# A change to a kernel

A Trainium2 kernel in raw Bass. Each change is traced through the code before it is run; then its result is given, and at the end why.

## The inputs

From the reference program:

~~~python
D_MODEL = 1024
BATCH = 1
SEQ = 1024
DEPTH = 1
HEAD_DIM = 64
D_MIX = D_MODEL
D_ATTN = D_MIX // 2
D_SGU = D_MIX - D_ATTN
N_ATTN_HEADS = D_ATTN // HEAD_DIM
N_SGU_GROUPS = D_SGU // HEAD_DIM
SGU_GROUP_DIM = D_SGU // N_SGU_GROUPS
D_IN_PROJ = 3 * D_ATTN + 2 * D_SGU
DILATED_BRANCHES = ((128, 1), (512, 4), (2048, 16))
SGU_CHUNK = 128
D_FF = 4 * D_MODEL
N_REL_BUCKETS = 32
REL_MAX_DISTANCE = 1024
RMS_EPS = 1e-6
LN_EPS = 1e-5
NEG_INF = -1e30
N_HEADS = 8
N_KV_HEADS = 2
ATTN_WIDTH = N_HEADS * HEAD_DIM
CONV_CH = D_MODEL - ATTN_WIDTH
N_IDX_HEADS = 8
IDX_DIM = 64
TOPK_MAX = 256
CONV_K = 31
D_FF_2 = 4 * D_MODEL
ROPE_THETA = 500000.0
Q_BLOCK = 128
EPS = 1e-6
SPLITS = (ATTN_WIDTH, N_KV_HEADS * HEAD_DIM, N_KV_HEADS * HEAD_DIM,
          N_IDX_HEADS * IDX_DIM, IDX_DIM, N_IDX_HEADS, 2 * CONV_CH)
D_IN = ATTN_WIDTH + 4 * N_KV_HEADS * HEAD_DIM // 2 + N_IDX_HEADS * IDX_DIM + IDX_DIM + N_IDX_HEADS + 2 * CONV_CH
_drawn_inputs = setup_inputs
def setup_inputs(seed=0):
    out = dict(first_inputs(seed))
    for name, value in second_inputs(seed + 1).items():
        if name != "x":
            out[name + "_2"] = value
    return out
def setup_inputs(seed=0):
    import zlib
    import numpy as np
    out = dict(_drawn_inputs(seed))
    spreads = {}
    factors = {'sgu_ln_b': 5.699,
     'b_ada_2': 6.038,
     'g_mix_2': 8.0,
     'conv_b_2': 56.694,
     'conv_norm_g_2': 44.689,
     'conv_norm_b_2': 64.0,
     'g_mlp_2': 8.0,
     'g_final_2': 8.408}
    for name, (base, spread) in spreads.items():
        noise = np.random.default_rng([zlib.crc32(name.encode()), seed]).standard_normal(out[name].shape)
        drawn = base * np.exp(spread * noise) if base else spread * noise
        out[name] = __import__('jax').numpy.asarray(drawn.astype(out[name].dtype))
    for name, factor in factors.items():
        out[name] = (out[name] * factor).astype(out[name].dtype)
    return out
~~~

## The kernel

This version passes the check below. Parts that the changes do not touch are left out, as marked.

~~~python
from contextlib import ExitStack
import numpy as np
import concourse.bass as bass
from concourse import mybir
F32 = mybir.dt.float32
F32R = mybir.dt.float32r
U32 = mybir.dt.uint32
U8 = mybir.dt.uint8
I32 = mybir.dt.int32
ACT = mybir.ActivationFunctionType
ALU = mybir.AluOpType
AX = mybir.AxisListType
P = 128
S = 1024
D = 1024
KT_N = D // P
HALF = 512
NT = S // P
DH = 64
HEADS = 8
ATT = HEADS * DH
# ... lines 22 to 39 left out
IN1, N_IN1 = 0, 20
OUT1 = IN1 + N_IN1
FFN1 = OUT1 + 8
# ... lines 43 to 61 left out
A_RAW = A_SMALL + 2560
A_WHI = A_RAW + 8192
A_WLO = A_WHI + 8192
A_XT = A_WLO + 8192
A_XH = A_XT + 32768
A_XL = A_XH + 32768
A_R = A_XL + 32768
# ... lines 69 to 95 left out
    def __init__(self, sem, n=0):
        self.sem, self.n = sem, n
# ... lines 98 to 104 left out
def build(nc, slabs, ada, xT, vecs, lnrow, sgu_wT, rel_bias, positions, consts, hot, outT, dbg=None):
    ctx = ExitStack()
    def at(name, shape, off, dt=F32):
        return nc.alloc_sbuf_tensor_at(name, shape, dt, offset=off)
    def sem(name):
        return ctx.enter_context(nc.semaphore(name))
    vec = at("vec", [P, N_VEC], A_VEC)
    cst = at("cst", [P, N_CONST], A_CONST)
    ident, swap, ones, flip = (cst[:, n * P:(n + 1) * P] for n in range(4))
# ... lines 114 to 121 left out
    whi = [at(f"whi{b}", [P, KT_N, P], A_WHI + 4096 * b, F32R) for b in range(2)]
    wlo = [at(f"wlo{b}", [P, KT_N, P], A_WLO + 4096 * b, F32R) for b in range(2)]
    XT = at("XT", [P, KT_N, S], A_XT)
    XH = at("XH", [P, KT_N, S], A_XH, F32R)
# ... lines 126 to 136 left out
    QT = at("QT", [P, 4, S], A_R)
    KT = at("KT", [P, 4, S], A_R + 16384)
    NAT = at("NAT", [P, 2, NT, ATT], A_R + 32768)
    TT = [at(f"TT{b}", [P, S], A_XT + 4096 * b) for b in range(2)]
    BIAS = [at(f"BIAS{b}", [P, 1920], A_XT + 8192 + 7680 * b) for b in range(2)]
    TAB = at("TAB", [P, N_TABLE], A_XL + 0)
    HOT = at("HOT", [P, N_TABLE], A_XL + 4 * N_TABLE)
    LNG = at("LNG", [P, 2, ATT], A_XT + 23552)
    SGW = at("SGW", [P, SGU_G, P], A_XT + 27648)
    A_V = A_R + 49152
    VV = at("VV", [P, 2 * NT, ATT], A_V)
    JUNK1 = at("JUNK1", [P, S], A_V + 8 * NT * ATT, mybir.dt.bfloat16)
# ... lines 149 to 156 stand in the diff
    OL = [at(f"OL{b}", [P, S], A_XL + 8192 + 4096 * b) for b in range(2)]
    VONE = [at(f"VONE{b}", [P, 2 * NT, P], A_R + 32768 + 8192 * b) for b in range(2)]
    ATTN = [KT[:, 1, :]] + [QT[:, k, :] for k in range(1, 4)]
    UH = at("UH", [P, KT_N, S], A_R, F32R)
    UL = at("UL", [P, KT_N, S], A_R + 32768, F32R)
    RELU = at("RELU", [P, S], A_R + 65536)
# ... lines 163 to 180 left out
    ANG = [at(f"ANG{b}", [P, S], A_XH + 4096 * b) for b in range(2)]
    TURN, ROUND = at("TURN", [P, S], A_XH + 8192), at("ROUND", [P, S], A_XH + 12288)
    POSI = at("POSI", [P, S], A_XH + 16384, I32)
    M2 = [at(f"M2_{r}", [P, 4, S], A_XH + 16384 * r, F32R) for r in range(2)]
    KS2 = [at(f"KS2_{r}", [P, S], A_COS + 4096 * r, F32R) for r in range(2)]
    KL2 = [at(f"KL2_{r}", [P, S], at_r, F32R) for r, at_r in enumerate((A_COS + 8192, A_XL + 24576))]
# ... lines 187 to 189 left out
    BAND = [at(f"BAND{b}", [P, PHASES * BLOCKS, CB], at_b) for b, at_b in enumerate((A_R + 24576, A_R + 29184, A_R + 33792, A_WHI, A_WLO))]
    VO2 = [at(f"VO2_{r}", [P, NT, P], at_r) for r, at_r in enumerate((A_R + 40960, A_R + 20480))]
# ... lines 192 to 201 left out
    o = A_XT
# ... lines 203 to 213 left out
    assert o <= A_XH
    MASKR = at("MASKR", [P, 3 * P], A_SIG, F32R)
    MK = [at(f"MK{b}", [P, S], at_b, F32R) for b, at_b in enumerate((A_R + 16384, A_SIG))]
    G = [nc.alloc_psum_tensor(f"G{b}", [P, 2, HALF], F32) for b in range(2)]
    TP = [nc.alloc_psum_tensor(f"TP{b}", [P, 2, HALF], F32) for b in range(2)]
    x_spill = nc.dram_tensor("x_spill", [D, S], F32, kind="Internal").ap()
    tab_spill = nc.dram_tensor("tab_spill", [HEADS * N_TABLE], F32, kind="Internal").ap()
# ... lines 221 to 249 left out
    hi_ready, lo_ready = sem("hi_ready"), sem("lo_ready")
    slab_done = sem("slab_done")
# ... lines 252 to 255 left out
    bias_loaded = [sem(f"bias_loaded{b}") for b in range(2)]
    x_hi, x_split = sem("x_hi"), sem("x_split")
    turned_in, turned, turn_out = sem("turned_in"), sem("turned"), sem("turn_out")
    sq_ready, sq_used = sem("sq_ready"), sem("sq_used")
    stat_ready, var_ready, root_ready = sem("stat_ready"), sem("var_ready"), sem("root_ready")
    diag_ready, spread_ready, hf_ready = sem("diag_ready"), sem("spread_ready"), sem("hf_ready")
# ... lines 262 to 268 stand in the diff
    st_ready, st_taken, pt_ready, pt_used = sem("st_ready"), sem("st_taken"), sem("pt_ready"), sem("pt_used")
    sums_out = sem("sums_out")
    inverse_ready, att_scaled = sem("inverse_ready"), sem("att_scaled")
    least_scores, least_taken, shift_ready = sem("least_scores"), sem("least_taken"), sem("shift_ready")
    s2_ready, p2_ready, p2_used = sem("s2_ready"), sem("p2_ready"), sem("p2_used")
    sums2_out, inverse2_ready, att2_scaled = sem("sums2_out"), sem("inverse2_ready"), sem("att2_scaled")
# ... lines 275 to 305 left out
    Gf, TPf = [flat(t) for t in G], [flat(t) for t in TP]
    UNITS2 = [(i, r) for i in range(NT) for r in ((0, 1) if i < NT - 1 else (1, 0))]
    STEPS = [(u, c) for u, (i, r) in enumerate(UNITS2) for c in range(i + 1)]
    last_step = [max(n for n, (v, _) in enumerate(STEPS) if v == u) for u in range(len(UNITS2))]
# ... lines 310 to 340 left out
    def halves(h):
        a, b = slice(0, DH), slice(DH, P)
        return (b, a) if h % 2 else (a, b)
# ... lines 344 to 346 left out
    def near_window(t):
        return min(max(P * t - DH, 0), S - 2 * P)
    def near_keys(back, t):
        return back[:, S - P * (t + 1):S - P * t]
    def far_keys(back, tile):
        c, a = divmod(tile, 2)
        first = S - 1 - c - 4 * (P * a + P - 1)
        return back[:, first:first + 4 * P - 3:4]
    by_class = lambda t: t.rearrange("p (u c) -> p c u", c=4)
    def near_queries(q, t):
        u0 = near_window(t) // 4
        return q.rearrange("p (c u) -> p c u", c=4)[:, :, u0:u0 + DH]
    def guard_out(p):
        return G[p % 2] if p < GUARD_EARLY else TP[0]
    def strip(h, d):
        s_ = STRIP[h % 2][:, 0, :] if d < 4 else STRIP[h % 2][:, 1, :]
        if d < 4:
            offs = [near_window(t) - P * t + P for t in (2 * d, 2 * d + 1)]
            dims = [[offs[1] - offs[0], 2], [1, 4], [4, DH]]
# ... lines 366 to 388 left out
    def _(sp):
# ... lines 390 to 400 left out
        def next_slab(g):
            sp.wait_ge(lo_ready, g - 1)
            load(g, g % 2)
        def load_pairs(first, end):
            with sp.Fori(first, end) as t:
                for j in range(2):
                    sp.wait_ge(lo_ready, t * 2 + (1 + j))
# ... lines 408 to 417 left out
        def to_channels(j, g):
# ... lines 419 to 422 left out
            for at_p in range(PHASES):
                p = PHASES - 1 - at_p
                sp.dma_start(YC[CB * g:CB * (g + 1), j, p * S // PHASES:(p + 1) * S // PHASES],
                             XP[j % 2][CB * at_p:CB * (at_p + 1), g, 0:S // PHASES]).then_inc(conv_out, 16)
# ... lines 427 to 443 left out
    def _(pool):
# ... lines 445 to 449 left out
        pool.dma_start(tab_spill.rearrange("(h n) -> h n", h=HEADS), TAB[0:HEADS, :]).then_inc(tab_stored, 16)
# ... lines 451 to 459 left out
        pool.dma_start(SGW[:, :, :], sgu_wT.rearrange("p (g t) -> p g t", g=SGU_G)).then_inc(sgu_loaded, 16)
        for r in range(2):
            pool.dma_start(LNG[:, r, :], lnrow[r:r + 1, :].broadcast_to([P, ATT])).then_inc(sgu_loaded, 16)
        load_bias(0)
        load_bias(1)
        pool.wait_ge(gated, SGU_G)
# ... lines 466 to 477 stand in the diff
            pool.wait_ge(values_ready, min(h + 3, HEADS))
            if h:
                pool.wait_ge(att_scaled, h)
            pool.tensor_tensor(ATTN[h // 2][own, :], OL[h % 2][own, :], ATTN[h // 2][own, :], ALU.mult).then_inc(att_scaled, 1)
        def head_values(h):
            if h >= 2:
                pool.wait_ge(pt_used, NT * (h - 1))
            if h >= 3:
                pool.wait_ge(att_scaled, h - 2)
            pool.tensor_copy(VONE[h % 2][:, :, h % 2 * DH:(h % 2 + 1) * DH],
                             VV[:, :, h * DH:(h + 1) * DH]).then_inc(values_ready, 1)
        pool.wait_ge(ones_set, 2)
        pool.wait_ge(turned, 20)
        pool.wait_ge(turn_out, 16)
        for b in range(2):
# ... lines 493 to 503 stand in the diff
                load_bias(h + 2)
            if h >= 2:
                head_values(h)
                scale_head(h - 2)
            if 2 <= h + 1 < HEADS:
                pool.wait_ge(st_taken, NT * h)
                load_strips(h + 1)
        scale_head(HEADS - 2)
        scale_head(HEADS - 1)
# ... lines 513 to 531 left out
        with pool.Fori(0, 22) as t:
            for b in range(2):
                pool.wait_ge(ada_loaded[b], t * 16 + 16)
                pool.tensor_tensor(ADA[b][:, :, :], ADA[b][:, :, :],
                                   silc[:, :].unsqueeze(2).broadcast_to([P, KT_N, P]), ALU.mult).then_inc(ada_prod, 1)
                pool.wait_ge(ada_red, t * 2 + (1 + b))
                ada_load(t * 2 + (2 + b), b)
        pool.wait_ge(slab_done, 1 + IN2 - 8)
        pool.dma_start(POSI[:, :], positions.broadcast_to([P, S])).then_inc(pos_loaded, 16)
        for b in range(2):
            pool.wait_ge(ada_loaded[b], 16 * 23)
            pool.tensor_tensor(ADA[b][:, :, :], ADA[b][:, :, :],
                               silc[:, :].unsqueeze(2).broadcast_to([P, KT_N, P]), ALU.mult).then_inc(ada_prod, 1)
            pool.wait_ge(ada_red, 45 + b)
            ada_load(46 + b, b)
        for b in range(2):
            pool.wait_ge(ada_loaded[b], 16 * 24)
            pool.tensor_tensor(ADA[b][:, :, :], ADA[b][:, :, :],
                               silc[:, :].unsqueeze(2).broadcast_to([P, KT_N, P]), ALU.mult).then_inc(ada_prod, 1)
        pool.wait_ge(spilled, 16)
        pool.wait_ge(slab_done, 1 + IN2)
# ... lines 553 to 565 left out
        pool.dma_start(KI[DH:P, :], KI[0:DH, :]).then_inc(ki_doubled, 16)
        for n, i in enumerate(range(TOPK_TILE, NT)):
            pool.wait_ge(idx_added, HEADS * (n + 1))
# ... lines 569 to 571 left out
        pool.wait_ge(idx_scores, HEADS * NQ)
        for r in range(2):
            pool.memset(VO2[r][:, :, DH:P], 1.0).then_inc(ones2_set, 1)
# ... lines 575 to 581 left out
        def scale_unit(u):
            i, r = UNITS2[u]
            pool.wait_ge(inverse2_ready, u + 1)
            for odd in range(2):
                if u or odd:
                    pool.wait_ge(att2_scaled, 2 * u + odd)
                by_head = lambda t: t[0:DH, :].rearrange("p (j q) -> p j q", j=4)[:, odd::2, :]
                own = slice(odd * DH, (odd + 1) * DH)
                pool.tensor_tensor(QT2[own, 2 * r:2 * r + 2, i * P:(i + 1) * P], by_head(OL2[u % 2]), by_head(INV[u % 2]),
# ... lines 591 to 609 left out
    def _(act):
# ... lines 611 to 614 left out
        def hi(g, b, h):
            act.wait_ge(raw_loaded[b], h * 16 + 16)
            if not (isinstance(g, int) and g < 2):
                act.wait_ge(slab_done, g)
            act.activation(whi[b][:, :, :].rearrange("p k n -> p (k n)"), raw[b][:, :], ACT.Copy).then_inc(hi_ready, 1)
        def hi_next(g, b, h):
            hi(g + 1, 1 - b, h + (1 if b else 0))
# ... lines 622 to 638 left out
        hi(0, 0, 0)
        hi(1, 1, 0)
# ... lines 641 to 643 left out
        for q in range(PHASES):
            of_q = slice(CB * q, CB * (q + 1))
            act.activation(eye[of_q, :], ident[of_q, of_q], ACT.Copy).then_inc(eye_ready, 1)
            for g in range(PHASES):
                act.activation(phase_b[of_q, 4 * g:4 * g + 4], vec[CB * g:CB * (g + 1), VCOL["conv_b"]:VCOL["conv_b"] + 4],
                               ACT.Copy).then_inc(eye_ready, 1)
        act.activation(silc[:, :], vec[:, VCOL["c"]:VCOL["c"] + 8], ACT.Silu).then_inc(silc_ready, 1)
        splits(KT_N, 0)
        def to_qk(dst, scale, off):
            def body(m, g, b, h):
                hi_next(g, b, h)
                act.wait_ge(slab_done, g + 2)
                act.activation(dst[:, bass.ds(m + (-off), 1), :].rearrange("p a t -> p (a t)")
                               if not isinstance(m, int) else dst[:, m - off, :],
                               Gf[b], ACT.Copy, scale=scale).then_inc(psum_free[b], 1)
            return body
        def to_tt(func, n0):
            def body(m, g, b, h):
                if isinstance(m, int) and m == n0:
                    hi(g + 2, b, h + 1)
                elif not (isinstance(m, int) and m == n0 + 1):
                    hi_next(g, b, h)
                act.wait_ge(slab_done, g + 2)
# ... lines 667 to 672 left out
        for m in range(4):
            g = IN1 + S_Q1 + m
            hi_next(g, g % 2, g // 2)
            act.wait_ge(slab_done, g + 2)
            act.activation(QT[:, m, :], Gf[g % 2], ACT.Copy, scale=DH ** -0.5).then_inc(psum_free[g % 2], 1)
            if m == 2:
                norm_root()
# ... lines 680 to 693 stand in the diff
            act.activation(QR[m % 2][:, :].rearrange("p (t c) -> p t c", c=P)[:, :, ::-1],
                           QT[:, m, :].rearrange("p (t c) -> p t c", c=P), ACT.Copy, scale=-1.0).then_inc(rounded, 1)
        def operands(h):
            own = halves(h)[0]
            if h < 2:
# ... lines 699 to 707 stand in the diff
                act.wait_ge(row_loaded[h % 2], 64 * (h // 2))
            act.activation(ROW8[h % 2][0:NT, :].rearrange("i (c v) -> i c v", c=4),
                           TP[0][0:NT, 0, 0:P].rearrange("i (v c) -> i c v", c=4), ACT.Copy).then_inc(row_made, 1)
        def sums_copy(h):
            act.wait_ge(pt_used, NT * (h + 1))
            if h >= 2:
                act.wait_ge(att_scaled, h - 1)
            for b in range(2):
                act.activation(OL[h % 2][:, b * HALF:(b + 1) * HALF], TP[1][:, b, :], ACT.Copy).then_inc(sums_out, 1)
        def inverse(h):
            own, other = halves(h)
            act.wait_ge(sums_out, 2 * h + 2)
# ... lines 720 to 725 stand in the diff
            operands(0)
            guard_row(0)
            operands(1)
            round_pair(1)
            for n in range(NT * HEADS):
                h, d = divmod(n, NT)
                if d == 4 and h + 1 < HEADS:
                    guard_row(h + 1)
                act.wait_ge(st_taken, n + 1)
# ... lines 735 to 742 stand in the diff
                    sums_copy(h - 1)
                if d == 3 and h:
# ... lines 745 to 750 stand in the diff
            act.wait_ge(guard_scores, 6 * NT)
            act.wait_ge(att_scaled, 2 * k + 2)
            act.activation(XH[:, k, :], ATTN[k], ACT.Copy).then_inc(x_hi, 1)
        def turned_hi(k0, n, base):
            for k in range(n):
                act.wait_ge(turned, base + k + 1)
                act.activation(XH[:, k0 + k, :], TPf[(base + k) % 2], ACT.Copy).then_inc(x_hi, 1)
        act.wait_ge(slab_done, 1 + OUT1)
# ... lines 759 to 761 left out
        for k in range(2, 4):
            act.wait_ge(st_ready, NT * HEADS)
            attended(k)
        def out_squares(g0, src):
            for m in range(8):
                g = g0 + m
                if m:
                    hi_next(g, g % 2, g // 2)
                    square(m - 1, src, taken(g - 1))
            square(7, src, taken(g))
        out_squares(OUT1, ACC)
        hi_next(FFN1, FFN1 % 2, FFN1 // 2)
# ... lines 774 to 778 left out
        def first_slab(m):
            g = FFN1 + m
            hi(g + 2, g % 2, g // 2 + 1)
            act.wait_ge(slab_done, g + 2)
# ... lines 783 to 787 left out
        def ffn(g0, which):
            def group(grp, last=False):
                for m in range(16):
# ... lines 791 to 793 left out
                    if start and m == (0 if which else 4):
                        hi(g + 2, b, h + 1)
                    elif not (start and m < (2 if which else 6)):
                        hi(grp * 16 + (g + 1), 1 - b, h + (1 if b else 0))
                    if m < 8:
# ... lines 799 to 805 left out
                        else:
                            act.wait_ge(slab_done, grp * 16 + (g + 2))
# ... lines 808 to 810 left out
                        act.activation(UH[:, m, :], (USQ if which else RELU)[:, :], ACT.Copy).then_inc(u_hi, 1)
# ... lines 812 to 819 left out
            if which == 0:
                hi_next(IN2, IN2 % 2, IN2 // 2)
# ... lines 822 to 824 left out
        act.wait_ge(slab_done, 1 + IN2)
# ... lines 826 to 838 left out
        def step(m, func=ACT.Copy, scale=1.0, dst=None, waits=()):
            g = IN2 + m
            if m == 0:
                hi(g + 2, g % 2, g // 2 + 1)
            act.wait_ge(slab_done, g + 2)
# ... lines 844 to 847 left out
            if 0 < m < N_IN2 - 2:
                hi(g + 2, g % 2, g // 2 + 1)
# ... lines 850 to 853 left out
        for i in range(TOPK_TILE, NT):
            for h in range(HEADS):
# ... lines 856 to 858 left out
                act.activation(T2[n % 2][:, 0:P * (i + 1)], Gf[n % 2][:, 0:P * (i + 1)], ACT.Relu,
                               scale=DH ** -0.5).then_inc(idx_relu, 1)
                n += 1
        act.wait_ge(idx_added, HEADS * NQ)
# ... lines 863 to 880 left out
        EARLY = 2 * P
        def query_high(r, cols):
            own = halves(r)[0]
            act.activation(M2[r][own, :, cols], QT2[own, :, cols], ACT.Copy).then_inc(stack_hi, 1)
        count_signs(bits_beside[4])
        for m in range(5, N_IN2):
            if m < S_CONV:
                step(m, dst=T2[m % 2][:, :], scale=-DH ** -0.5 if m < S_K else 1.0, waits=[(roped, m - 1)])
# ... lines 889 to 895 left out
            if m == 12:
                act.wait_ge(roped, 10)
                for r in range(2):
                    for at_p in halves(r):
                        act.activation(KS2[r][at_p, :], KT2[halves(r)[0], :], ACT.Copy).then_inc(stack_hi, 1)
                act.activation(UNIT[:, :], ident, ACT.Copy).then_inc(consts_ready, 1)
                act.activation(MINUS[:, :], ones, ACT.Copy, scale=-1.0).then_inc(consts_ready, 1)
        act.wait_ge(slab_done, 1 + OUT2)
# ... lines 904 to 907 left out
        act.activation(MASKR[:, :], MASK01[:, :], ACT.Copy).then_inc(consts_ready, 1)
# ... lines 909 to 917 left out
        def sums_inverse(u):
# ... lines 919 to 921 left out
            act.activation(OL2[u % 2][:, :], TP[1][:, u % 2, :], ACT.Copy).then_inc(sums2_out, 1)
            act.wait_ge(sums2_out, u + 1)
            act.activation(OL2[u % 2][DH:P, :], OL2[u % 2][DH:P, :], ACT.Ln).then_inc(act_seq, 1)
            aseq.n += 1
            aseq.wait(act)
            act.activation(INV[u % 2][0:DH, :], OL2[u % 2][DH:P, :], ACT.Exp, scale=-1.0).then_inc(inverse2_ready, 1)
        def shift(u):
# ... lines 929 to 933 left out
            for j in range(4):
                act.activation(diagonal(u)[:, j, :], ident, ACT.Copy, scale=least_col[:, 4 * u + j:4 * u + j + 1]).then_inc(shift_ready, 1)
# ... lines 936 to 940 left out
        for n in range(len(STEPS)):
# ... lines 942 to 944 left out
            act.activation(PT2[n % 4][:, :], G[0][:, n % 2, :], ACT.Exp, scale=-1.0).then_inc(p2_ready, 1)
# ... lines 946 to 954 left out
            if n == FIRST_STEP + CONV_STEPS + 2:
                act.wait_ge(conv_used, PE_GROUPS)
                hi(OUT2, OUT2 % 2, OUT2 // 2)
            if n == FIRST_STEP + CONV_STEPS + 3:
                hi(OUT2 + 1, (OUT2 + 1) % 2, (OUT2 + 1) // 2)
# ... lines 960 to 966 left out
        for j in range(4):
# ... lines 968 to 974 left out
            act.activation(XH[:, 4 + j, :].rearrange("p (n q) -> p n q", q=PHASES), in_time(HC[j % 2][:, :]), ACT.Copy).then_inc(x_hi, 1)
        act.wait_ge(att2_scaled, 2 * len(UNITS2))
        for k in range(4):
            act.activation(XH[:, k, :], QT2[:, k, :], ACT.Copy).then_inc(x_hi, 1)
        out_squares(OUT2, XT)
        hi_next(FFN2, FFN2 % 2, FFN2 // 2)
# ... lines 981 to 985 left out
    def _(pe):
        t_sq, t_stat, t_sqr = Tally(sq_used), Tally(stat_ready), Tally(sq_ready)
        t_diag, t_spread = Tally(diag_ready), Tally(spread_ready)
        def product(g, b, h, xh, xl, fresh=None, base=0, before_last=None, order=range(KT_N)):
            pe.wait_ge(lo_ready, g + 1)
            pe.wait_ge(psum_free[b], h + 1)
            for at_k, k in enumerate(order):
                if fresh is not None:
                    pe.wait_ge(fresh, base + at_k + 1)
                if before_last and at_k == KT_N - 1:
                    before_last()
                for n, (w, x) in enumerate(((whi, xh), (whi, xl), (wlo, xh))):
                    for half in range(2):
                        last = pe.matmul(G[b][:, half, :], w[b][:, k, :], x[:, k, half * HALF:(half + 1) * HALF],
# ... lines 1000 to 1006 stand in the diff
                if step < KT_N:
                    pe.wait_ge(fresh, base + step + 1)
                for one, at_k in ((g, step), (g + 1, step - PAIR_LAG)):
# ... lines 1010 to 1015 stand in the diff
                                             start=(at_k == 0 and n == 0), stop=(at_k == KT_N - 1 and n == 2))
                    if at_k == KT_N - 1:
                        last.then_inc(slab_done, 1)
        def fill(n, g):
            pe.wait_ge(lo_ready, g + 1)
            pe.wait_ge(psum_free[g % 2], g // 2 + 1)
            for _ in range(n):
                pe.matmul(G[g % 2][:, 1, :], whi[g % 2][:, 0, :], whi[g % 2][:, 0:4, :], start=True, stop=True)
# ... lines 1024 to 1026 left out
        def columns(src, out, first, last):
            for t in range(NT):
                ins = pe.matmul(out[:, 0, t:t + 1], src[:, t * P:(t + 1) * P], ones[:, 0:1], start=(first and t == 0), stop=last,
# ... lines 1030 to 1042 left out
        def norm_spread(dg):
            t_diag.wait(pe, 1)
            for half in range(2):
                last = pe.matmul(TP[0][:, half, :], ones, dg[:, half * 4:half * 4 + 4, :].rearrange("p t n -> p (t n)"),
# ... lines 1047 to 1055 left out
        for c in range(N_TABLE // HALF):
            last = pe.matmul((G[0], G[1], TP[0])[c // 2][0:HEADS, c % 2, :], RB[0:33, :], HOT[0:33, c * HALF:(c + 1) * HALF],
# ... lines 1058 to 1080 left out
        for m in range(13, 17):
# ... lines 1082 to 1086 left out
            for g in (2 * m - 26, 2 * m - 25):
                if g >= 2:
                    pe.wait_ge(gated, g - 1)
                pe.matmul(TP[g % 2][:, 0, :], SGW[:, g, :], NAT[:, 1, :, g * DH:(g + 1) * DH],
# ... lines 1091 to 1093 left out
        def turn_values(j):
            g = IN1 + S_V1 + j
            pe.wait_ge(psum_free[g % 2], g // 2 + 2)
            for which, keys in ((1, near_keys), (0, far_keys)):
                par = 1 - which
                pe.wait_ge(turn_out, 8 + 2 * j + par - 1)
                for t in range(NT):
                    src = keys(TT[g % 2], t)
# ... lines 1102 to 1117 left out
        def guard(p):
            h, i = divmod(p, NT)
            own = halves(h)[0]
# ... lines 1121 to 1130 left out
            for _ in range(2 if p < NT else 1):
                for half in range(2):
                    last = pe.matmul(guard_out(p)[:, half, :], QR[h // 2 % 2][own, i * P:(i + 1) * P],
                                     KR[h // 2 % 2][own, half * HALF:(half + 1) * HALF], start=True, stop=True)
            last.then_inc(guard_scores, 1)
        def guard_row(h):
            pe.wait_ge(guard_taken, NT * (h + 1))
            pe.matmul(TP[0][0:NT, 0, 0:P], nega[:, NT * (h % 2):NT * (h % 2 + 1)], flip, start=True, stop=True).then_inc(row_ready, 1)
# ... lines 1139 to 1159 stand in the diff
            pe.wait_ge(pt_ready, n + 1)
            if d == 0:
                pe.wait_ge(values_ready, h + 1)
                pe.wait_ge(ones_set, 4)
            if d < 2 and h:
                pe.wait_ge(sums_out, 2 * h - 1 + d)
            for j in range(2):
                p = PT[n % 4][:, j * 2 * P:(j + 1) * 2 * P]
                for b in range(2):
                    if d < 4:
                        t = 2 * d + j
                        u0 = near_window(t) // 4
                        lo_u, hi_u = max(u0, b * P), min(u0 + DH, (b + 1) * P)
                        if lo_u < hi_u:
                            last = pe.matmul(by_class(TP[1][:, b, :])[:, :, lo_u - b * P:hi_u - b * P], VONE[h % 2][:, NT + t, :],
# ... lines 1175 to 1181 left out
        def dilated_attention():
# ... lines 1183 to 1197 left out
            for n in range(NT * HEADS + PV_BEHIND):
                p = n + GUARD_AHEAD
                if n < NT * HEADS:
                    scores_by_key(n)
                if p % NT == 0 and p <= NT * HEADS:
# ... lines 1203 to 1205 left out
                if p < NT * HEADS:
                    guard(p)
        dilated_attention()
        product_pair(OUT1, XH, XL, x_split, 8, order=(4, 5, 6, 7, 0, 1, 2, 3))
        slabs_of(pe, OUT1, 2, 8, x1)
        norm(FFN1, 22)
        def ffn(g0, which, xbase):
            def ada_sum(grp, a):
                pe.wait_ge(ada_red, grp * 12 + (a + 1))
                col = grp * 12 + a
                pe.matmul(TP[1][:, 1, col:col + 1] if isinstance(col, int) else TP[1][:, 1, bass.ds(col, 1)], RED[a % 2][:, :], ones[:, 0:1],
# ... lines 1217 to 1262 left out
        for m in range(5):
# ... lines 1264 to 1270 left out
            if m == 1:
                for t in range(NT):
                    last = pe.transpose(TP[1][:, 0, t * 8:t * 8 + 8], T2[0][DH:DH + 8, t * P:(t + 1) * P],
                                        ident[DH:DH + 8, DH:DH + 8])
# ... lines 1275 to 1280 left out
        for i in range(TOPK_TILE, NT):
            for h in range(HEADS):
                at_p = slice((h % 2) * DH, (h % 2 + 1) * DH)
                if n >= 2:
                    pe.wait_ge(idx_relu, n - 1)
                for c in range(0, i + 1, 4):
                    cw = min(4, i + 1 - c) * P
                    last = pe.matmul(G[n % 2][:, c // 4, 0:cw], QI[at_p, h // 2, i * P:(i + 1) * P],
                                     KI[at_p, c * P:c * P + cw], start=True, stop=True)
# ... lines 1290 to 1335 left out
        def scores_by_key2(n):
            u, c = STEPS[n]
            i, r = UNITS2[u]
            tile, keys = slice(i * P, (i + 1) * P), slice(c * P, (c + 1) * P)
# ... lines 1340 to 1343 left out
            mask = MASKR[:, (i and P) + c * P:(i and P) + (c + 1) * P] if i < TOPK_TILE else MK[i % 2][:, keys]
            out = G[0][:, n % 2, :]
            pe.matmul(out, KS2[r][:, keys], M2[r][:, :, tile], start=True, stop=False)
            pe.matmul(out, KL2[r][:, keys], M2[r][:, :, tile], start=False, stop=False)
            pe.matmul(out, MINUS[:, :], diagonal(u)[:, :, :], start=False, stop=False)
            pe.matmul(out, mask, UNIT[:, :].unsqueeze(1).broadcast_to([P, 4, P]), start=False, stop=True).then_inc(s2_ready, 1)
# ... lines 1350 to 1361 left out
        def conv_means():
# ... lines 1363 to 1365 left out
            for half in range(2):
                for j in range(4):
                    last = pe.matmul(TP[0][:, half, :], ones, YC[:, j, half * HALF:(half + 1) * HALF],
                                     start=(j == 0), stop=(j == 3))
            last.then_inc(conv_mean, 1)
        def sparse_attention():
# ... lines 1372 to 1382 left out
            for n in range(len(STEPS) + PV_BEHIND):
# ... lines 1384 to 1395 left out
                if n == STAT_AT:
                    norm_stat(4, SSQ2, G[1])
# ... lines 1398 to 1406 left out
    def _(dve):
# ... lines 1408 to 1416 left out
        for n, s in enumerate((slab_done, psum_free[0], psum_free[1], usq_ready, mod_col, mod_col)):
            dve.memset(keep[:, n:n + 1], 0).then_inc(s, 1)
        def lo(g, b):
            dve.wait_ge(hi_ready, g + 1)
            dve.tensor_tensor(wlo[b][:, :, :].rearrange("p k n -> p (k n)"), raw[b][:, :],
                              whi[b][:, :, :].bitcast(F32).rearrange("p k n -> p (k n)"), ALU.subtract).then_inc(lo_ready, 1)
# ... lines 1423 to 1436 left out
        def norm(width, eps, tiles=KT_N, sq=SQ, ssq=SSQ, dg=DG, first=0, stat=TP[1], between=None, last_on_pe=False, summed=None):
# ... lines 1438 to 1452 left out
            t_diag.inc(dve.tensor_tensor(dg[:, :, :], ident.unsqueeze(1).broadcast_to([P, NT, P]),
                                         rstd[:, :].unsqueeze(2).broadcast_to([P, NT, P]), ALU.mult))
            t_spread.wait(dve, 1)
        def split_norm(scale, bias, base):
            def low(k):
                dve.wait_ge(x_hi, base + k + 1)
                hi_part = XH[:, k, :].bitcast(F32)
                if bias is None:
                    dve.tensor_tensor(XL[:, k, :], HF[k % 2][:, :], hi_part, ALU.subtract).then_inc(x_split, 1)
                else:
                    dve.scalar_tensor_tensor(out=XL[:, k, :], in0=HF[k % 2][:, :], scalar=bias(k), in1=hi_part,
                                             op0=ALU.add, op1=ALU.subtract).then_inc(x_split, 1)
# ... lines 1465 to 1484 left out
        for b, made in enumerate((Gf[0], Gf[1], TPf[0])):
            last = dve.tensor_scalar(TAB[0:HEADS, b * S:(b + 1) * S], made[0:HEADS, :], -1.0, None, ALU.mult)
        last.then_inc(tab_copied, 1)
        lo(0, 0)
        lo(1, 1)
# ... lines 1490 to 1492 left out
        def only_lo(m, g, b, h):
            lo(g + 1, 1 - b)
# ... lines 1495 to 1499 left out
        def sgu_norm():
# ... lines 1501 to 1508 left out
            for t in range(NT):
                last = dve.tensor_scalar(NAT[:, 1, t, :], NAT[:, 1, t, :], mv3[:, t, 0:1], rstd[:, t:t + 1],
                                         ALU.subtract, ALU.mult)
            seq(last)
        def sgu_affine(r, op):
            last = dve.tensor_tensor(NAT[:, 1, :, :], NAT[:, 1, :, :],
                                     LNG[:, r, :].unsqueeze(1).broadcast_to([P, NT, ATT]), op)
# ... lines 1516 to 1519 left out
        def gate(g):
            dve.wait_ge(mixed_mm, g + 1)
            z = NAT[:, 0, :, g * DH:(g + 1) * DH]
            dve.scalar_tensor_tensor(out=z, in0=TP[g % 2][:, 0, :].rearrange("p (n c) -> p n c", n=NT),
                                     scalar=V("sgu_b", g), in1=z, op0=ALU.add, op1=ALU.mult).then_inc(gated, 1)
        def turned_values(j):
            for which in (1, 0):
# ... lines 1527 to 1533 stand in the diff
            if m == 10:
                sgu_norm()
                dve.wait_ge(sgu_loaded, 48)
            if m == 11:
                sgu_affine(0, ALU.mult)
            if m == 12:
# ... lines 1540 to 1547 left out
        def turned_lo(k0, n, base, xbase, between=None):
            for k in range(n):
# ... lines 1550 to 1553 left out
                dve.tensor_tensor(XL[:, k0 + k, :], TPf[(base + k) % 2], XH[:, k0 + k, :].bitcast(F32),
                                  ALU.subtract).then_inc(x_split, 1)
# ... lines 1556 to 1567 left out
        def biased(n):
# ... lines 1569 to 1571 left out
            dve.wait_ge(st_ready, n + 1)
# ... lines 1573 to 1576 left out
            dve.tensor_tensor(split(PT[n % 4][:, :]), split(G[n % 4 // 2][:, n % 2, :]), strip(h, d), ALU.subtract).then_inc(st_taken, 1)
        def dilated_attention():
            guard(0)
            guard(1)
            turned_lo(4, 4, 16, 8, lambda k: guard(k + 2))
            for p in range(6, GUARD_AHEAD):
                guard(p)
            for n in range(NT * HEADS):
# ... lines 1585 to 1592 stand in the diff
            dve.wait_ge(x_hi, 12 + k + 1)
            if k == 2:
                dve.wait_ge(att_scaled, HEADS)
            dve.tensor_tensor(XL[:, k, :], ATTN[k], XH[:, k, :].bitcast(F32), ALU.subtract).then_inc(x_split, 1)
        for m in range(8):
            g = OUT1 + m
            if m:
                lo(g + 1, (g + 1) % 2)
                add_square(m - 1)
            dve.wait_ge(slab_done, g + 2)
            dve.tensor_copy(ACC[:, m, :], Gf[g % 2]).then_inc(psum_free[g % 2], 1)
        norm(D, RMS_EPS, first=7, between=lambda: lo(FFN1 + 1, (FFN1 + 1) % 2), last_on_pe=True)
        def low_scaled(k):
            dve.wait_ge(x_hi, 16 + k + 1)
            dve.scalar_tensor_tensor(out=XL[:, k, :], in0=XT[:, k, :], scalar=V("g_pre_ffn", k),
                                     in1=XH[:, k, :].bitcast(F32), op0=ALU.mult, op1=ALU.subtract).then_inc(x_split, 1)
# ... lines 1609 to 1612 left out
        for k in range(2, KT_N):
            if k == 4:
                lo(FFN1 + 2, FFN1 % 2)
# ... lines 1616 to 1618 left out
        norm(D, RMS_EPS, first=KT_N, between=lambda: lo(FFN1 + 3, (FFN1 + 1) % 2))
# ... lines 1620 to 1624 left out
        def angles(m):
# ... lines 1626 to 1628 left out
            if m in (9, 12):
                quarter = 0.25 if m == 9 else 0.0
                seq(dve.tensor_scalar(ROUND[:, :], TURN[:, :], float(1 / (2 * np.pi)), quarter, ALU.mult, ALU.add))
                seq(dve.tensor_scalar(ROUND[:, :], ROUND[:, :], MAGIC, MAGIC, ALU.add, ALU.subtract))
# ... lines 1633 to 1642 left out
        def ffn(g0, which, scale):
            def group(grp, first=False, last=False):
                for m in range(16):
                    g, b = g0 + m, (g0 + m) % 2
                    start = isinstance(grp, int) and grp == 0
                    if start and which == 0 and m < 2:
                        lo(g + 4, b)
                    elif start and m == (0 if which else 4):
                        lo(g + 2, b)
                    elif not (start and m < (2 if which else 6)):
                        lo(grp * 16 + (g + 1), 1 - b)
# ... lines 1654 to 1659 left out
                    if m < 8:
# ... lines 1661 to 1666 left out
                        elif which == 0:
                            dve.wait_ge(slab_done, grp * 16 + (g + 2))
# ... lines 1669 to 1680 left out
                        dve.tensor_tensor(UL[:, m, :], (USQ if which else RELU)[:, :], UH[:, m, :].bitcast(F32),
                                          ALU.subtract).then_inc(u_split, 1)
                    else:
                        if last and m > 8:
                            add_square(m - 9, SQF, SSQF)
                        dve.wait_ge(slab_done, grp * 16 + (g + 2))
# ... lines 1687 to 1703 left out
        for r, name in enumerate(("g_mix", "g_mlp")):
# ... lines 1705 to 1707 left out
        norm(D, RMS_EPS, KT_N, SQF, SSQF, DGF, first=7, between=lambda: lo(IN2 + 1, (IN2 + 1) % 2), last_on_pe=True)
# ... lines 1709 to 1727 left out
        for m in range(1, 5):
            lo(IN2 + m + 1, (IN2 + m + 1) % 2)
            rope(m - 1, KI[:, :] if m == 1 else QI[:, m - 2, :])
            if m == 1:
                dve.wait_ge(wi_turned, 1)
                seq(dve.tensor_scalar(wi[:, :], TP[1][:, 0, 0:8 * NT], float(np.float32(HEADS ** -0.5)), None, ALU.mult))
        rope(4, QI[:, 3, :])
        lo(IN2 + 6, (IN2 + 6) % 2)
        n = 0
        for i in range(TOPK_TILE, NT):
            sc = SC[:, score_at(i):score_at(i + 1)]
            for h in range(HEADS):
# ... lines 1740 to 1748 left out
        tiles = [(n, i, SC[:, score_at(i):score_at(i + 1)]) for n, i in enumerate(range(TOPK_TILE, NT))]
        t_bit, t_counted = Tally(cand_ready), Tally(act_counted)
        def count(which, op, level):
            for r, n in enumerate(which):
# ... lines 1753 to 1792 left out
        def select_mask(i):
# ... lines 1794 to 1806 left out
            dve.scalar_tensor_tensor(out=MK[i % 2][:, 0:w], in0=out_of, scalar=BIG, in1=equal, op0=ALU.mult,
                                     op1=ALU.subtract).then_inc(masks_made, 1)
            dve.wait_ge(masks_made, i - TOPK_TILE + 1)
        def key_low(r, cols=slice(0, S)):
            own = halves(r)[0]
            dve.wait_ge(stack_hi, 2 * r + 2)
            if r:
                dve.wait_ge(slab_done, 1 + OUT2)
            for at_p in halves(r):
                dve.tensor_tensor(KL2[r][at_p, cols], KT2[own, cols], KS2[r][own, cols].bitcast(F32), ALU.subtract).then_inc(stack_lo, 1)
        EARLY = 2 * P
        def query_low(r, cols):
            own, other = halves(r)
            dve.wait_ge(stack_hi, 4 + r + (1 if cols.start == 0 else 3))
            dve.tensor_tensor(M2[r][other, :, cols], QT2[own, :, cols], M2[r][own, :, cols].bitcast(F32), ALU.subtract).then_inc(stack_lo, 1)
        def band(n):
# ... lines 1823 to 1826 left out
            if n == PHASES:
                dve.wait_ge(slab_done, 1 + OUT2)
# ... lines 1829 to 1832 left out
            dve.tensor_tensor(band_of(n)[:, :, :], eye[:, :].unsqueeze(1).broadcast_to([P, PHASES * BLOCKS, CB]),
                              WT[j > 0][:, j, g, :].unsqueeze(2).broadcast_to([P, PHASES * BLOCKS, CB]), ALU.mult).then_inc(band_ready, 1)
# ... lines 1835 to 1838 left out
        for m in range(5, 19):
            if m < N_IN2 - 2:
                lo(IN2 + m + 2, (IN2 + m + 2) % 2)
            if 6 <= m <= 10:
                rope(m - 1, QT2[:, m - 6, :] if m < 10 else KT2[:, :])
            if m == 11:
                dve.wait_ge(v2_turned, 1)
                for r in range(2):
                    dve.tensor_copy(VO2[r][:, :, 0:DH], TPf[1].rearrange("p (t c) -> p t c", t=NT)[:, :, r * DH:(r + 1) * DH]).then_inc(v2_ready, 1)
# ... lines 1848 to 1864 left out
        first_cols, rest = slice(0, EARLY), slice(EARLY, S)
# ... lines 1866 to 1904 left out
        for u in range(-MIN_AHEAD, len(UNITS2)):
# ... lines 1906 to 1918 left out
            if u == -2:
                query_low(0, rest)
                band(4)
            if u == -1:
                key_low(1, rest)
                query_low(1, rest)
                band(5)
        for g in (OUT2, OUT2 + 1):
            lo(g, g % 2)
# ... lines 1928 to 1933 left out
        norm(ATT, RMS_EPS, 4, SQ2, SSQ2, DG2, first=4, stat=G[1])
# ... lines 1935 to 1937 left out
        for j in range(4):
            dve.wait_ge(x_hi, 32 + j + 1)
            dve.tensor_tensor(XL[:, 4 + j, :].rearrange("p (n q) -> p n q", q=PHASES), in_time(HC[j % 2][:, :]),
                              XH[:, 4 + j, :].bitcast(F32).rearrange("p (n q) -> p n q", q=PHASES), ALU.subtract).then_inc(x_split, 1)
        dve.wait_ge(att2_scaled, 2 * len(UNITS2))
        dve.wait_ge(p2_used, len(STEPS))
        for k in range(4):
            dve.wait_ge(x_hi, 36 + k + 1)
            dve.tensor_tensor(XL[:, k, :], QT2[:, k, :], XH[:, k, :].bitcast(F32), ALU.subtract).then_inc(x_split, 1)
        dve.wait_ge(x_back, 16)
        for m in range(8):
# ... lines 1949 to 1952 left out
            dve.wait_ge(slab_done, g + 2)
# ... lines 1954 to 1970 left out
def kernel(**inputs):
# ... lines 1972 to 1975 left out
    one, pair = P, DH
# ... lines 1977 to 2024 left out
~~~

## The check

Each version is built for the chip and then run in the instruction-level simulator with its race detector on. The run must end, and the outputs must be finite and agree with the reference within bounds. A version can fail by a data race, a semaphore race, a deadlock, NaN or inf, wrong values, a read of memory that it has not written, or a refusal by the build. The simulator fills memory that was never written with NaN and refuses most reads of bytes that still belong to an earlier tile. The race detector takes semaphore waits and drains, with what follows from them, as order. Queue order serves between TensorE's matmuls and transposes, except in the row-tile case below; on another engine it does not order a compute instruction's write after an earlier compute instruction's read, whatever the distance. It also counts as data races, when nothing orders them, two engines on one PSUM bank and 32-partition quadrant, reads included; two matmuls from different row tiles of one tiling mode into one bank and quadrant; and two Pool instructions in which different Q7 cores both read or both write the same 16 partitions, the cores being counted from each operand's start partition. A wait on an engine's compute instruction covers its earlier compute instructions. Most reads of SBUF or PSUM bytes last written under another tensor's name are refused, padding included.

## Change 1, to the kernel above

~~~diff
--- before.py
+++ after.py
@@ -149,8 +149,11 @@
     assert A_V + 8 * NT * ATT + 2 * S <= nc.sbuf_usable_end
     STRIP = [at(f"STRIP{b}", [P, 2, 384], A_XT + 23552 + 3072 * b) for b in range(2)]
     ROW8 = [at(f"ROW8_{b}", [P, P], A_XT + 29696 + 512 * b) for b in range(2)]
-    KA = [at(f"KA{b}", [P, S], A_XT + 4096 * b) for b in range(2)]
-    QA = [at(f"QA{b}", [P, S], A_XH + 8192 + 4096 * b) for b in range(2)]
+    KH = [at(f"KH{b}", [P, S], A_XT + 4096 * b, F32R) for b in range(2)]
+    QHL = [at(f"QHL{b}", [P, S], A_XH + 8192 + 4096 * b, F32R) for b in range(2)]
+    KLO = [at(f"KLO{b}", [P, S], A_WLO + 4096 * b, F32R) for b in range(2)]
+    QHR = [at(f"QHR{b}", [P, S], A_WHI + 4096 * b, F32R) for b in range(2)]
+    FILL = [at(f"FILL{n}", [P, S], (A_WLO, A_WHI)[n % 2] + 4096 * (n // 2)) for n in range(4)]
     QR = [at("QR0", [P, S], A_XH, F32R), at("QR1", [P, S], A_R, F32R)]
     KR = [at("KR0", [P, S], A_XH + 4096, F32R), at("KR1", [P, S], A_R + 16384, F32R)]
     PT = [at(f"PT{b}", [P, HALF], A_XL + 2048 * b) for b in range(4)]
@@ -262,7 +265,7 @@
     strip_loaded = [sem(f"strip_loaded{b}") for b in range(2)]
     row_loaded = [sem(f"row_loaded{b}") for b in range(2)]
     rounded, operands_ready, ones_set = sem("rounded"), sem("operands_ready"), sem("ones_set")
-    zeros_set = sem("zeros_set")
+    zeros_set, lows_ready = sem("zeros_set"), sem("lows_ready")
     values_ready = sem("values_ready")
     guard_scores, guard_taken = sem("guard_scores"), sem("guard_taken")
     row_ready, row_made = sem("row_ready"), sem("row_made")
@@ -466,12 +469,29 @@
         load_strips(0)
         load_strips(1)
         pool.wait_ge(turned, 16)
+        pool.wait_ge(slab_done, 1 + OUT1)
         for b in range(2):
-            pool.memset(KA[b][DH:P, :], 0.0).then_inc(zeros_set, 1)
-            pool.memset(QA[b][DH:P, :], 0.0).then_inc(zeros_set, 1)
+            other = halves(b)[1]
+            for rest in FILL[2 * b:2 * b + 2]:
+                pool.memset(rest[other, :], 0.0).then_inc(zeros_set, 1)
         pool.wait_ge(zeros_set, 4)
         for b in range(2):
-            pool.memset(KA[b][DH:DH + 1, :], 1.0).then_inc(ones_set, 1)
+            row = halves(b)[1].start
+            pool.memset(FILL[2 * b][row:row + 1, :], 1.0).then_inc(ones_set, 1)
+        def low_parts(h):
+            own, other = halves(h)
+            pool.wait_ge(operands_ready, 4 * (h + 1))
+            pool.tensor_tensor(KLO[h % 2][own, ::-1], KT[own, h // 2, :], KH[h % 2][own, ::-1].bitcast(F32),
+                               ALU.subtract).then_inc(lows_ready, 1)
+            in_class = lambda t: t.rearrange("p (c u) -> p c u", c=4)
+            pool.wait_ge(ones_set, 4)
+            pool.wait_ge(values_ready, max(h, 2))
+            if h > 2:
+                pool.wait_ge(att_scaled, h - 2)
+            pool.wait_ge(lows_ready, 2 * h + 1)
+            pool.tensor_tensor(in_class(QHL[h % 2][other, :]), by_class(QT[own, h // 2, :]),
+                               in_class(QHL[h % 2][own, :].bitcast(F32)), ALU.subtract).then_inc(lows_ready, 1)
+            pool.wait_ge(lows_ready, 2 * h + 2)
         def scale_head(h):
             own = halves(h)[0]
             pool.wait_ge(inverse_ready, h + 1)
@@ -493,11 +513,13 @@
             head_values(b)
             pool.memset(VONE[b][:, :, (1 - b) * DH:(2 - b) * DH], 1.0).then_inc(ones_set, 1)
         for h in range(HEADS):
+            low_parts(h)
             pool.wait_ge(row_made, h + 1)
             if h >= 2:
                 pool.wait_ge(st_ready, NT * (h - 1))
+            row = halves(h)[1].start
             for c in range(4):
-                pool.dma_start(QA[h % 2][DH:DH + 1, c * 2 * P:(c + 1) * 2 * P],
+                pool.dma_start(QHR[h % 2][row:row + 1, c * 2 * P:(c + 1) * 2 * P],
                                ROW8[h % 2][0:NT, c * 32:(c + 1) * 32]).then_inc(row_loaded[h % 2], 16)
             if h + 2 < HEADS:
                 pool.wait_ge(guard_taken, NT * (h + 1))
@@ -680,14 +702,16 @@
         slabs_of(act, IN1, S_K1, S_V1, to_qk(KT, 1.0, S_K1))
         for j in range(4):
             g = IN1 + S_V1 + j
-            hi_next(g, g % 2, g // 2)
+            if j < 3:
+                hi_next(g, g % 2, g // 2)
             act.wait_ge(slab_done, g + 2)
             act.wait_ge(turned, 8 if j < 2 else 8 + 2 * (j - 1))
             act.activation(TT[g % 2][:, ::-1], Gf[g % 2], ACT.Copy).then_inc(psum_free[g % 2], 1)
         def round_pair(m):
             if m == 1:
                 act.wait_ge(rounded, 2)
-                act.wait_ge(operands_ready, 4)
+                act.wait_ge(operands_ready, 8)
+                act.wait_ge(lows_ready, 4)
             if m >= 2:
                 act.wait_ge(guard_scores, 2 * NT * (m - 1))
             act.activation(KR[m % 2][:, :], KT[:, m, :], ACT.Copy).then_inc(rounded, 1)
@@ -699,9 +723,11 @@
                 act.wait_ge(turned, 16)
             else:
                 act.wait_ge(st_ready, NT * (h - 1))
-            act.activation(KA[h % 2][0:DH, ::-1], KT[own, h // 2, :], ACT.Copy).then_inc(operands_ready, 1)
-            act.activation(QA[h % 2][0:DH, :].rearrange("p (c u) -> p c u", c=4), by_class(QT[own, h // 2, :]),
-                           ACT.Copy).then_inc(operands_ready, 1)
+            for at_p in halves(h):
+                act.activation(KH[h % 2][at_p, ::-1], KT[own, h // 2, :], ACT.Copy).then_inc(operands_ready, 1)
+            for q in (QHL, QHR):
+                act.activation(q[h % 2][own, :].rearrange("p (c u) -> p c u", c=4), by_class(QT[own, h // 2, :]),
+                               ACT.Copy).then_inc(operands_ready, 1)
         def guard_row(h):
             act.wait_ge(row_ready, h + 1)
             if h >= 2:
@@ -720,6 +746,8 @@
             act.activation(OL[h % 2][other, :], OL[h % 2][other, :], ACT.Ln).then_inc(act_seq, 1)
             aseq.n += 1
             aseq.wait(act)
+            if h < 2:
+                act.wait_ge(lows_ready, 2 * (h + 3))
             act.activation(ATTN[h // 2][own, :], OL[h % 2][other, :], ACT.Exp, scale=-1.0).then_inc(inverse_ready, 1)
         def dilated_attention():
             act.preload_act_table_set("natural_log_exp_and_others")
@@ -735,8 +763,9 @@
                 act.activation(PT[n % 4][:, :], PT[n % 4][:, :], ACT.Exp).then_inc(pt_ready, 1)
                 if n in (10, 26):
                     round_pair(n // 16 + 2)
-                if n == 40:
-                    hi_next(OUT1, OUT1 % 2, OUT1 // 2)
+                if n == NT * (HEADS - 1) + 1:
+                    act.wait_ge(st_ready, NT * (HEADS - 1))
+                    hi(OUT1, OUT1 % 2, OUT1 // 2)
                 if d == 1 and 1 <= h < HEADS - 1:
                     operands(h + 1)
                 if d == 2 and h:
@@ -745,6 +774,8 @@
                     inverse(h - 1)
                 if n in (52, 60):
                     attended(n // 8 - 6)
+            act.wait_ge(st_ready, NT * HEADS)
+            hi(OUT1 + 1, (OUT1 + 1) % 2, (OUT1 + 1) // 2)
             sums_copy(HEADS - 1)
             inverse(HEADS - 1)
         def attended(k):
@@ -1000,7 +1031,7 @@
                                          start=(at_k == 0 and n == 0), stop=(at_k == KT_N - 1 and n == 2))
             last.then_inc(slab_done, 1)
         def product_pair(g, xh, xl, fresh, base, order=range(KT_N)):
-            pe.wait_ge(lo_ready, g + 2)
+            pe.wait_ge(lo_ready, g + 1)
             for one in (g, g + 1):
                 pe.wait_ge(psum_free[one % 2], one // 2 + 1)
             for step in range(KT_N + PAIR_LAG):
@@ -1010,6 +1041,8 @@
                     if not 0 <= at_k < KT_N:
                         continue
                     b, k = one % 2, order[at_k]
+                    if (one, at_k) == (g + 1, 0):
+                        pe.wait_ge(lo_ready, g + 2)
                     for n, (w, x) in enumerate(((whi, xh), (whi, xl), (wlo, xh))):
                         for half in range(2):
                             last = pe.matmul(G[b][:, half, :], w[b][:, k, :], x[:, k, half * HALF:(half + 1) * HALF],
@@ -1139,21 +1172,24 @@
         def scores_by_key(n):
             h, d = divmod(n, NT)
             if d == 0:
-                pe.wait_ge(operands_ready, 2 * (h + 1))
+                pe.wait_ge(operands_ready, 4 * (h + 1))
+                pe.wait_ge(lows_ready, 2 * (h + 1))
                 pe.wait_ge(row_loaded[h % 2], 64 * (h // 2 + 1))
                 pe.wait_ge(ones_set, 2)
             if n == 0:
                 pe.wait_ge(guard_taken, GUARD_EARLY)
             if n >= 4:
                 pe.wait_ge(st_taken, n - 3)
-            k, q = KA[h % 2][:, :], QA[h % 2][:, :]
             for j in range(2):
-                if d < 4:
-                    keys, queries = near_keys(k, 2 * d + j), near_queries(q, 2 * d + j)
-                else:
-                    c = d - 4
-                    keys, queries = far_keys(k, 2 * c + j), q[:, c * 2 * P:(c + 1) * 2 * P]
-                last = pe.matmul(G[n % 4 // 2][:, n % 2, j * 2 * P:(j + 1) * 2 * P], keys, queries, start=True, stop=True)
+                for n_part, (k, q) in enumerate(((KH, QHL), (KLO, QHR))):
+                    k, q = k[h % 2][:, :], q[h % 2][:, :]
+                    if d < 4:
+                        keys, queries = near_keys(k, 2 * d + j), near_queries(q, 2 * d + j)
+                    else:
+                        c = d - 4
+                        keys, queries = far_keys(k, 2 * c + j), q[:, c * 2 * P:(c + 1) * 2 * P]
+                    last = pe.matmul(G[n % 4 // 2][:, n % 2, j * 2 * P:(j + 1) * 2 * P], keys, queries,
+                                     start=(n_part == 0), stop=(n_part == 1))
             last.then_inc(st_ready, 1)
         def weighted_values(n):
             h, d = divmod(n, NT)
@@ -1527,7 +1563,7 @@
                 dve.wait_ge(turned, 8 + 2 * j + 2 - which)
                 dve.tensor_copy(VV[:, which * NT:(which + 1) * NT, j * P:(j + 1) * P], TPf[1 - which].rearrange("p (t c) -> p t c", t=NT)).then_inc(turn_out, 1)
         for m in range(20):
-            if m:
+            if 0 < m < N_IN1 - 1:
                 lo(IN1 + m + 1, (m + 1) % 2)
             if 2 <= m < 10:
                 turned_tile(m - 2)
@@ -1585,8 +1621,9 @@
                 biased(n)
                 if n + GUARD_AHEAD < NT * HEADS:
                     guard(n + GUARD_AHEAD)
-                if n == NT * HEADS - 6:
-                    lo(OUT1 + 1, (OUT1 + 1) % 2)
+                if n == NT * HEADS - 5:
+                    lo(OUT1, OUT1 % 2)
+            lo(OUT1 + 1, (OUT1 + 1) % 2)
         dilated_attention()
         dve.wait_ge(pt_used, NT * HEADS)
         for k in range(4):
~~~

### Trace

1. The hunks, in order.
- SBUF names: `KA`/`QA` go. `KH` (A_XT), `QHL` (A_XH+8192), `KLO` (A_WLO) and `QHR` (A_WHI) come as F32R. `FILL[0..3]` is F32, at WLO+0, WHI+0, WLO+4096, WHI+4096.
- Semaphore `lows_ready` is added.
- Pool setup: waits `slab_done, 1 + OUT1`, then memsets halves and one row of `FILL`. `low_parts` is added.
- Pool head loop: `low_parts(h)` first; the row DMA now targets `QHR`.
- ACT V1: `hi_next` is skipped at j=3. `round_pair(1)` waits 8 and 4.
- ACT `operands`: four copies, so four increments.
- ACT `inverse`: waits `lows_ready` for h<2.
- ACT attention: `hi(OUT1)` at n=57, `hi(OUT1+1)` after the loop.
- PE `product_pair`: `lo_ready` wait split in two.
- PE `scores_by_key`: two accumulated matmuls, new waits.
- DVE: the input loop's last `lo` is removed; `lo(OUT1)` at n=59, `lo(OUT1+1)` after the loop.

2. Addresses. A_WHI and A_WLO are 8192 bytes each, so two 4096-byte slots each fit. `FILL[0]` and `FILL[2]` are `KLO[0]`, `KLO[1]`; `FILL[1]` and `FILL[3]` are `QHR[0]`, `QHR[1]`. No growth.

3. Reuse of the weight buffers. Does a memset hit a weight still being read? Pool waits `slab_done` 21 with OUT1=20, so the initial one plus all 20 input slabs have finished. ACT's `hi(20)` moved out of V1, so whi is not rewritten. ACT's own V1 copies waited up to `slab_done, g + 2` = 21 before `operands(0)`. Closed.

4. hi/lo sequence. DVE's m loop ends with `lo(19)` at m=18. The next is `lo(20)` at n=59, which waits `hi_ready` 21. ACT gives that at n=57 after `st_ready` 56, the end of head 6, the last user of slot 0. `hi(21)` waits `st_ready` 64, then DVE does `lo(21)`. The order of g stays 19, 20, 21. Raw 20 and 21 load after lo 18 and lo 19 (`lo_ready, g - 1`). DVE at n=59 needs only ACT's step 57, which needs `st_taken` 58: no cycle. `product_pair` waits 21, then 22 before one=g+1's first product. Whether a `fill` in the omitted attention lines used slab 20 cannot be settled; not relied on.

5. Startup on Pool and ACT. `ones_set` gets 2 from the rows and 2 from VONE, so `ones_set, 4` in `low_parts(0)` is met, with `values_ready` 2 from the two `head_values`. `operands(0)` gives `operands_ready` 4. ACT proceeds through `guard_row(0)` and `operands(1)` to 8. `round_pair(1)` then waits `lows_ready` 4, that is `low_parts(1)`. Pool reaches it after `row_made` 1, already given, and `guard_taken` 8, which `guard_row(0)` on PE also needed. No cycle.

6. Middle heads. `inverse(0)` at n=11 waits `lows_ready` 6. `low_parts(2)` needs `operands_ready` 12 from n=9, and Pool's h=1 trip needs `row_made` 2 (n=4), `guard_taken` 16, `st_taken` 8: all available. `inverse(1)` at n=19 waits 8. `low_parts(3)` needs `operands(3)` (n=17), and `scale_head(0)`, which needs `inverse_ready` 1 (n=11). Fine. h=7 waits `att_scaled` 5, given by `scale_head(4)` in trip 6. Closed.

7. Overwritten sources. `ATTN[0]` is `KT[:, 1, :]`, which heads 2 and 3 read in `low_parts`; the waits 6 and 8 in `inverse` cover this by half. `QR1`/`KR1` overlay QT and KT tile 0, and `round_pair(1)` waits for `lows_ready` 4. `KH`, `QHL` and `QHR` are rewritten after `st_ready, NT * (h - 1)`; PE's waits on `lows_ready` carry Pool's earlier reads. Closed.

8. Pool cores. Could a half operand starting at 64 meet a full-width one with different cores? For h=0, the 64-start write to `QHL` follows `ones_set` 4 and `values_ready` 2. For h=3, the 64-start `KLO` write follows `scale_head(0)`, which waited `values_ready` 3. The row memsets start where their half starts, so core 0 does both, after `zeros_set` 4. Closed.

9. Operand legality. Pool tensor_tensor reads and writes SBUF only; its two inputs share `own`. The row DMA goes from F32 `ROW8` to F32R `QHR`: the Trainium skill (DMA: Bandwidth & Descriptors) says a float32r destination always casts and that casts belong to GpSimd's path, and this DMA is on Pool. Each matmul writes 256 fp32 columns, half a bank, with the two parts consecutive: start on n_part 0, stop on 1. Closed.

10. Arithmetic. Part one gives Kh·Qh plus Kh·Ql over 128 rows. Part two gives Kl·Qh over own, plus 1·shift on one row and 0·0 on the other 63. The sum is the wanted score, if the fill rows are readable.

11. Who wrote all 128 rows of `KLO[0]`, under that name? PE takes `k[h % 2][:, :]` with k=`KLO`, then `near_keys`, which slices columns only: partitions 0..127 are read. Even heads have own=0:64. `low_parts` writes `KLO[h % 2][own, ::-1]`, rows 0..63. Rows 64..127 come only from `pool.memset(rest[other, :], 0.0)` and `pool.memset(FILL[2 * b][row:row + 1, :], 1.0)`, where the tensor is `FILL[0]`. Slot parity equals head parity, so no later head writes those rows as `KLO[0]`. Odd heads mirror this with rows 0..63 of `KLO[1]`.

12. The same question for `QHR[0]`. ACT writes own, the DMA writes row 64 as `QHR[0]`, and rows 65..127 hold `FILL[1]`'s zeros. So PE's second product of n=0 reads bytes in both operands that were last written under FILL names. The check refuses most reads of bytes last written under another tensor's name. Could the aliasing be a view? `at(f"FILL{n}", ...)` is a separate `nc.alloc_sbuf_tensor_at` with its own name, not a `.bitcast` of `KLO`, unlike `KH[...].bitcast(F32)`. The suspicion stands. Semaphores do not help: `ones_set` orders the memset, but not the ownership.

13. Weighing. Waits, counts and values trace clean in the printed lines. The first failing access is certain on every schedule: at h=0, d=0, j=0 the `KLO`/`QHR` matmul reads FILL-owned rows. It comes before any use of the delayed OUT1 weights. A builder objection to FILL's bytes feeding an F32R operand is possible, but no printed line shows one. The forecast is a refused read of another tensor's data.

Verdict before the run: it reads memory that it has not written, or goes out of bounds (chance of passing: 22 in 100).

### Result

The version read memory that it had not written, or went out of bounds.

~~~text
RuntimeError: Attempt to read data for sbuf tensor KLO0_95 (id: 52) accessed memory that's potentially conflicting with
  - FILL0_99 (line 108, 
~~~

## Trying a fix

Steps 11 and 12 found this: the printed part of the cut message pairs KLO0_95 with FILL0_99 over bytes only FILL writes. All four fill areas, KLO and QHR alike, must be written under their own names; Pool's tensor_tensor on `ones` supplies F32R zeros and ones.

~~~diff
--- before.py
+++ after.py
@@ -154,5 +154,4 @@
     KLO = [at(f"KLO{b}", [P, S], A_WLO + 4096 * b, F32R) for b in range(2)]
     QHR = [at(f"QHR{b}", [P, S], A_WHI + 4096 * b, F32R) for b in range(2)]
-    FILL = [at(f"FILL{n}", [P, S], (A_WLO, A_WHI)[n % 2] + 4096 * (n // 2)) for n in range(4)]
     QR = [at("QR0", [P, S], A_XH, F32R), at("QR1", [P, S], A_R, F32R)]
     KR = [at("KR0", [P, S], A_XH + 4096, F32R), at("KR1", [P, S], A_R + 16384, F32R)]
@@ -473,10 +472,14 @@
         for b in range(2):
             other = halves(b)[1]
-            for rest in FILL[2 * b:2 * b + 2]:
-                pool.memset(rest[other, :], 0.0).then_inc(zeros_set, 1)
+            one = ones[other, :].unsqueeze(1).broadcast_to([DH, NT, P])
+            for rest in (KLO[b], QHR[b]):
+                pool.tensor_tensor(rest[other, :].rearrange("p (t c) -> p t c", c=P), one, one,
+                                   ALU.subtract).then_inc(zeros_set, 1)
         pool.wait_ge(zeros_set, 4)
         for b in range(2):
             row = halves(b)[1].start
-            pool.memset(FILL[2 * b][row:row + 1, :], 1.0).then_inc(ones_set, 1)
+            one = ones[row:row + 1, :].unsqueeze(1).broadcast_to([1, NT, P])
+            pool.tensor_tensor(KLO[b][row:row + 1, :].rearrange("p (t c) -> p t c", c=P), one, one,
+                               ALU.mult).then_inc(ones_set, 1)
         def low_parts(h):
             own, other = halves(h)
~~~

Every filled row is now written as KLO or QHR, in F32R, by the same kind of Pool instruction that low_parts uses. Semaphore counts and SBUF space stay the same. The new reads of `ones` start at the same partition as their output, and the waits on zeros_set 4 and ones_set 2 precede the full-width head_values. The remaining risk is a left-out fill that waits for slab 20, or a hidden race in the attention lines. Chance of passing: 66 in 100.

The patched version passed the check.

The run confirms that the readers accept the rows once they are written as `KLO` and `QHR`, and that the build takes the new Pool writes; it was not run on a chip. The patch only quiets the check: the same 0.0 and 1.0 reach the same rows in the same order. It gives up input-free memsets for reads of `ones`. "bytes only FILL writes" is false: `lo` wrote them earlier through `wlo`.

## Why change 1 failed

The deciding rule is the check's: most reads of bytes last written under another tensor's name are refused. Before the change these operands were safe because `KA[b][DH:P, :]` and `QA[b][DH:P, :]` were memset under the names they were read by, and the row DMA wrote `QA` too.

On a chip only bytes matter: the Trainium skill's SBUF page describes an operand as a start address with steps and counts, no name. The zeros and ones lay at those addresses, ordered by `zeros_set`, `ones_set` and PE's wait on `ones_set`, so only the checker objects to this; a chip run is not run.

The trace in hindsight. Step 11 decided it, by asking who wrote rows 64 to 127 of `KLO[0]` and under which name. Step 12 adds `QHR[0]` with `FILL[1]`, the same fault, which the message does not show in its printed part. Step 3's figure 21 for ACT's V1 wait leans on `S_V1`, whose value is left out, and step 4 leaves the `fill` question to omitted lines. The patched version keeps the printed lines behind steps 4 to 10, apart from the `FILL` memsets that steps 5, 8 and 10 count on, so the check met no fault in them.

To carry over. When a change fills part of a buffer through a second tensor allocated at the same address, list all the bytes that each later read covers, on any engine and with padding included, and check that their last writer used the tensor by which they are read.
